# A change to a kernel

A Trainium2 kernel in Tile. Each change is traced through the code before it is run; then its result is given, and at the end why.

## The inputs

From the reference program:

~~~python
D_MODEL = 1024
BATCH = 1
SEQ = 256
DEPTH = 2
GRID_W = 64
CTX_LEN = 256
N_MIXERS = 2
N_A_LAYERS = (DEPTH + 1) // 2
N_B_LAYERS = DEPTH // 2
N_DENSE_LAYERS = (DEPTH + 1) // 2
N_MOE_LAYERS = DEPTH // 2
EPS = 1e-6
NEG_BIG = -1e30
HG_HEADS = 8
HG_DK = 128
HG_DV = D_MODEL // HG_HEADS
HG_FDIM = HG_HEADS * HG_DK
HG_IN_DIM = 3 * HG_FDIM + 2 * D_MODEL
HG_CHUNK = 32
SW_HEADS = 16
SW_KV_HEADS = 4
SW_GROUP = SW_HEADS // SW_KV_HEADS
SW_HEAD_DIM = 64
SW_Q_DIM = SW_HEADS * SW_HEAD_DIM
SW_KV_DIM = SW_KV_HEADS * SW_HEAD_DIM
SW_WINDOW = 128
SW_BLOCK = 128
ROPE_THETA = 10000.0
D_FF = 2816
N_EXPERTS = 8
TOP_K = 2
D_EXPERT = 3584
kernel_name = 'hybrid_hgrn2_swa_moe_diffusion_trunk'
_drawn_inputs = setup_inputs
def setup_inputs(seed: int = 0) -> dict:
    key = jax.random.key(seed)
    ks = jax.random.split(key, 20)
    d = D_MODEL
    nrm = lambda k, shape, s: jax.random.normal(k, shape, jnp.float32) * s
    return {
        'x': nrm(ks[0], (BATCH, SEQ, d), 1.0),
        'c': nrm(ks[1], (BATCH, d), 1.0),
        'ctx': nrm(ks[2], (BATCH, CTX_LEN, d), 1.0),
        'c_ctx': nrm(ks[3], (d,), 1.0),
        'w_mod': nrm(ks[4], (DEPTH, d, 6 * d), 0.5 * d ** -0.5),
        'b_mod': nrm(ks[5], (DEPTH, 6 * d), 0.01),
        'hg_w_in': nrm(ks[6], (N_A_LAYERS, d, HG_IN_DIM), d ** -0.5),
        'hg_lb_logits': nrm(ks[7], (N_A_LAYERS, 2, HG_FDIM), 1.0),
        'hg_norm_w': 1.0 + nrm(ks[8], (N_A_LAYERS, HG_DV), 0.1),
        'hg_w_out': nrm(ks[9], (N_A_LAYERS, d, d), d ** -0.5),
        'sw_w_qkv': nrm(ks[10], (N_B_LAYERS, d, SW_Q_DIM + 2 * SW_KV_DIM), d ** -0.5),
        'sw_q_norm': 1.0 + nrm(ks[11], (N_B_LAYERS, SW_HEAD_DIM), 0.1),
        'sw_k_norm': 1.0 + nrm(ks[12], (N_B_LAYERS, SW_HEAD_DIM), 0.1),
        'sw_sink': nrm(ks[13], (N_B_LAYERS, SW_HEADS), 1.0),
        'sw_w_out': nrm(ks[14], (N_B_LAYERS, SW_Q_DIM, d), SW_Q_DIM ** -0.5),
        'ff_w_gate_up': nrm(ks[15], (N_DENSE_LAYERS, d, 2 * D_FF), d ** -0.5),
        'ff_w_down': nrm(ks[16], (N_DENSE_LAYERS, D_FF, d), D_FF ** -0.5),
        'moe_router': nrm(ks[17], (N_MOE_LAYERS, d, N_EXPERTS), d ** -0.5),
        'moe_w_gate_up': nrm(ks[18], (N_MOE_LAYERS, N_EXPERTS, d, 2 * D_EXPERT), d ** -0.5),
        'moe_w_down': nrm(ks[19], (N_MOE_LAYERS, N_EXPERTS, D_EXPERT, d), D_EXPERT ** -0.5),
    }
def setup_inputs(seed=0):
    import zlib
    import numpy as np
    out = dict(_drawn_inputs(seed))
    spreads = {}
    factors = {'sw_q_norm': 8.0, 'sw_k_norm': 8.0, 'sw_sink': 8.0}
    for name, (base, spread) in spreads.items():
        noise = np.random.default_rng([zlib.crc32(name.encode()), seed]).standard_normal(out[name].shape)
        drawn = base * np.exp(spread * noise) if base else spread * noise
        out[name] = jnp.asarray(drawn.astype(out[name].dtype))
    for name, factor in factors.items():
        out[name] = (out[name] * factor).astype(out[name].dtype)
    return out
~~~

## The kernel

This version passes the check below. Parts that the changes do not touch are left out, as marked.

~~~python
from contextlib import ExitStack
import numpy as np
import concourse.bass as bass
import concourse.tile as tile
from concourse import mybir
F32 = mybir.dt.float32
F32R = mybir.dt.float32r
I32 = mybir.dt.int32
U32 = mybir.dt.uint32
AF = mybir.ActivationFunctionType
ALU = mybir.AluOpType
AX = mybir.AxisListType
PSUM = bass.MemoryType.PSUM
P = 128
D = 1024
KB = D // P
NT = 512
NCTX = 256
EPS = 1e-6
HEADS = 8
LEVELS = (1, 2, 4, 8, 16, 32, 64)
FB = 22
SW_H = 16
NE = 8
DE = 3584
EB = DE // P
EC = DE // 512
BIG = 3.0e38
def view(ap, off, dims):
    return bass.AP(tensor=ap.tensor, offset=ap.offset + off, ap=[list(ap.ap[0])] + [list(d) for d in dims])
class Trunk:
    def __init__(self, tc, ctx, ins, out):
        self.tc, self.nc, self.ins, self.out, self.ctx = tc, tc.nc, ins, out, ctx
        self.const = ctx.enter_context(tc.tile_pool(name="const", bufs=1))
        self.stream = ctx.enter_context(tc.tile_pool(name="stream", bufs=2))
        self.resident = ctx.enter_context(ExitStack())
        self.xp, self.hp, self.work = (self.pool(self.resident, n, "right") for n in ("xp", "hp", "work"))
        self.slots = {"raw": [(self.stream, 3)], "whi": [(self.stream, 2)], "wlo": [(self.stream, 2)]}
        self.turn = {"raw": 0, "whi": 0, "wlo": 0}
    def pool(self, es, name, side=None):
        return es.enter_context(self.tc.tile_pool(name=name, bufs=1, side=side, reuse_waits="tile"))
    def banks(self, es, **tags):
        self.ps = es.enter_context(self.tc.tile_pool(name="ps", bufs=1, space=PSUM, reuse_waits="tile"))
        self.tags = tags
    def bank(self, tag):
        return self.ps.tile([P, NT], F32, name="ps_" + tag, tag=tag, bufs=self.tags[tag])
    def more(self, pool, **bufs):
        for tag, n in bufs.items():
            self.slots[tag].append((pool, n))
            self.turn[tag] = 0
    def slot(self, tag, dtype):
        at = self.turn[tag]
        self.turn[tag] = (at + 1) % sum(n for _, n in self.slots[tag])
        for pool, n in self.slots[tag]:
            if at < n:
                return pool.tile([P, 2048], dtype, name=tag, tag=tag, bufs=n)
            at -= n
    def fewer(self):
        for tag in self.slots:
            self.slots[tag] = self.slots[tag][:1]
            self.turn[tag] = 0
    def raw(self, src, n):
        t = self.slot("raw", F32)
        self.nc.sync.dma_start(t[:, :n], src)
        return t[:, :n]
    def split_into(self, hi, lo, x):
        self.nc.scalar.activation(hi, x, AF.Copy)
        self.nc.vector.tensor_tensor(lo, x, hi.bitcast(F32), op=ALU.subtract)
    def weights(self, src, n):
        r = self.raw(src, n)
        hi, lo = self.slot("whi", F32R), self.slot("wlo", F32R)
        self.split_into(hi[:, :n], lo[:, :n], r)
        return hi[:, :n], lo[:, :n]
    def mm3(self, out, l, r, first, last):
        mm = self.nc.tensor.matmul
        mm(out, l[0], r[0], start=first, stop=False)
        mm(out, l[0], r[1], start=False, stop=False)
        mm(out, l[1], r[0], start=False, stop=last)
    def setup(self):
        nc = self.nc
        c = self.const
        self.ident = c.tile([P, P], F32, name="ident")
        nc.sync.dma_start(self.ident, self.ins["ident"])
        ct = c.tile([P, KB, 2], F32, name="ct")
        nc.sync.dma_start(ct, self.ins["cT"])
        self.x = self.xp.tile([P, KB, NT], F32, name="x")
        for d in range(0, KB, 4):
            nc.sync.dma_start(self.x[:, d:d + 4], self.ins["xT"][:, d:d + 4])
        self.bmod = c.tile([P, 2, 48], F32, name="bmod")
        nc.sync.dma_start(self.bmod, self.ins["bmod"])
        self.ones = c.tile([P, P], F32, name="ones")
        nc.vector.memset(self.ones, 1.0)
        self.cs = c.tile([P, KB, 32], F32, name="cs")
        nc.vector.memset(self.cs, 0.0)
        sg = c.tile([P, KB, 2], F32, name="sg")
        nc.scalar.activation(sg, ct, AF.Sigmoid)
        nc.vector.tensor_tensor(self.cs[:, :, 0:2], ct, sg, op=ALU.mult)
        self.warm = c.tile([P, 2], F32, name="warm")
        nc.vector.memset(self.warm, EPS)
        self.mod = [c.tile([P, 48, 2], F32, name=f"mod{i}") for i in range(2)]
    def modulation(self, cc):
        nc = self.nc
        part = self.bank("a")
        for kh in range(2):
            w = self.raw(self.ins["wmod0"][cc, kh], 2048).rearrange("p (k n) -> p k n", k=4)
            for j in range(4):
                nc.tensor.matmul(part[32 * j:32 * j + 32, :], self.cs[:, kh * 4 + j, :], w[:, j, :],
                                 start=(kh == 0), stop=(kh == 1), tile_position=(0, 32 * j))
        psb = self.work.tile([P, NT], F32, name="psb", tag="w2", bufs=6)
        nc.scalar.copy(psb, part)
        def finish():
            tr = self.bank("a")
            for f in range(4):
                nc.tensor.transpose(tr[:, f * P:(f + 1) * P], psb[:, f * P:(f + 1) * P], self.ident)
            m = self.mod[0][:, cc * 4:cc * 4 + 4, :]
            nc.vector.tensor_reduce(m, tr.rearrange("p (f j m) -> p f m j", f=4, j=4)[:, :, 0:2, :], axis=AX.X, op=ALU.add)
            self.modbias(0, cc * 4, 4)
        return finish
    def modbias(self, layer, f, n):
        m = self.mod[layer][:, f:f + n, :]
        b = self.bmod[:, layer, f:f + n].unsqueeze(2).to_broadcast([P, n, 2])
        self.nc.vector.tensor_tensor(m, m, b, op=ALU.add)
        if f // 8 in (1, 4):
            self.nc.vector.tensor_scalar(m, m, 1.0, None, op0=ALU.add)
    def modulation1(self, c):
        nc = self.nc
        w = self.raw(self.ins["wmod1"][c], 2048).rearrange("p (b k) -> p b k", b=2)
        for b in range(2):
            for who in range(2):
                nc.vector.scalar_tensor_tensor(self.junk, w[:, b], 1.0, self.crow[:, who], op0=ALU.mult, op1=ALU.mult,
                                               accum_out=self.mod[1][:, 2 * c + b, who:who + 1])
        self.modbias(1, 2 * c, 2)
    def mcol(self, layer, part, d, who):
        return self.mod[layer][:, part * 8 + d, who:who + 1]
    def squares(self, d, c0=0):
        nc, w = self.nc, self.work
        n = NT - c0
        sq = w.tile([P, NT], F32, name="sq", tag="w2", bufs=6)
        nc.scalar.activation(sq[:, :n], self.x[:, d, c0:], AF.Square)
        if d == 0:
            self.sqacc = sq
        elif d < KB - 1:
            nc.vector.tensor_tensor(self.sqacc[:, :n], self.sqacc[:, :n], sq[:, :n], op=ALU.add)
        else:
            nc.scalar.activation(self.warm[:, 1:2], self.warm[:, 0:1], AF.Abs_reciprocal_sqrt)
            ssq = self.bank("c")
            nc.tensor.matmul(ssq[:, :n], self.ones, self.sqacc[:, :n], start=True, stop=False)
            nc.tensor.matmul(ssq[:, :n], self.ones, sq[:, :n], start=False, stop=True)
            self.rstd = w.tile([P, NT], F32, name="rstd", tag="w2", bufs=6)
            ms = w.tile([P, NT], F32, name="ms", tag="w2", bufs=6)
            tmp = w.tile([P, NT], F32, name="nt", tag="w2", bufs=6)
            self.rsqrt(self.rstd[:, :n], ssq[:, :n], 1.0 / D, ms[:, :n], tmp[:, :n])
    def rsqrt(self, out, x, scale, ms, tmp):
        nc = self.nc
        nc.scalar.activation(out, x, AF.Abs_reciprocal_sqrt, scale=scale, bias=self.warm[:, 0:1])
        nc.vector.tensor_scalar(ms, x, scale, EPS, op0=ALU.mult, op1=ALU.add)
        nc.vector.tensor_tensor(tmp, out, out, op=ALU.mult)
        nc.vector.scalar_tensor_tensor(tmp, tmp, -0.5, ms, op0=ALU.mult, op1=ALU.mult)
        nc.vector.scalar_tensor_tensor(out, tmp, 1.5, out, op0=ALU.add, op1=ALU.mult)
    def modulated(self, layer, part, c0=0, emit=None):
        nc = self.nc
        n = NT - c0
        if not emit:
            hi = self.hp.tile([P, KB, NT], F32R, name="hhi", tag="hhi")
            lo = self.hp.tile([P, KB, NT], F32R, name="hlo", tag="hlo")
        halves = [(NCTX, NT, 0)] if c0 else [(0, NCTX, 1), (NCTX, NT, 0)]
        for d in range(KB):
            t = self.work.tile([P, NT], F32, name="nrm", tag="w2", bufs=6)
            for a, b, who in halves:
                u = t[:, a - c0:b - c0]
                scale, shift = self.mcol(layer, part + 1, d, who), self.mcol(layer, part, d, who)
                nc.vector.scalar_tensor_tensor(u, self.x[:, d, a:b], scale, self.rstd[:, a - c0:b - c0], op0=ALU.mult, op1=ALU.mult)
                if emit:
                    nc.vector.tensor_scalar(u, u, shift, None, op0=ALU.add)
                else:
                    nc.scalar.activation(hi[:, d, a:b], u, AF.Identity, bias=shift)
                    nc.vector.scalar_tensor_tensor(lo[:, d, a:b], u, shift, hi[:, d, a:b].bitcast(F32), op0=ALU.add, op1=ALU.subtract)
            if emit:
                emit(d, t[:, :n])
        return None if emit else (hi, lo)
    def residual(self, layer, part, d, y, c0=0):
        for a, b, who in ([(NCTX, NT, 0)] if c0 else [(0, NCTX, 1), (NCTX, NT, 0)]):
            self.nc.vector.scalar_tensor_tensor(self.x[:, d, a:b], y[:, a - c0:b - c0], self.mcol(layer, part, d, who),
                                                self.x[:, d, a:b], op0=ALU.mult, op1=ALU.add)
    def hgrn2(self):
        nc, ins = self.nc, self.ins
        with ExitStack() as es:
            self.banks(es, a=5, b=2, c=1)
            done = [self.modulation(cc) for cc in range(4)]
            for f in done:
                f()
            for d in range(KB):
                self.squares(d)
            h = self.modulated(0, 0)
            hw = self.pool(es, "hw")
            masks = hw.tile([P, 5, 32], mybir.dt.uint8, name="masks")
            nc.vector.tensor_copy(masks, self.raw(ins["masks"], 160).rearrange("p (l t) -> p l t", l=5))
            normw = hw.tile([P, P], F32, name="normw")
            nc.sync.dma_start(normw, ins["normw"])
            lg = hw.tile([P, 2, HEADS], F32, name="lg")
            nc.sync.dma_start(lg, ins["lb"])
            ex = hw.tile([P, 2, HEADS], F32, name="lex")
            lb = hw.tile([P, 2, HEADS], F32, name="lbd")
            om = hw.tile([P, 2, HEADS], F32, name="lom")
# ... lines 205 to 208 left out
            nc.vector.tensor_tensor(lb, ex, ex, op=ALU.subtract)
            nc.vector.tensor_scalar(om, lb, -1.0, 1.0, op0=ALU.mult, op1=ALU.add)
            V, G = [None] * 4, [None] * 4
            rT = hw.tile([P, HEADS, NT], F32, name="rT")
            def tok_major(src, c):
                acc = [self.bank("a") for _ in range(2)]
                w = [t.rearrange("p (k n) -> p k n", k=KB) for t in self.weights(src[c], 2048)]
                for i in range(4):
                    for k in range(KB):
                        self.mm3(acc[i // 2][:, i % 2 * 256:i % 2 * 256 + 256], [t[:, k, i * P:(i + 1) * P] for t in h],
                                 [t[:, k, :] for t in w], k == 0, k == KB - 1)
                return acc
            def values(c):
                V[c] = hw.tile([P, 4, 256], F32, name="V", tag="V", bufs=2)
                for i, a in enumerate(tok_major(ins["wv"], c)):
                    nc.scalar.copy(V[c][:, 2 * i:2 * i + 2].rearrange("p a b -> p (a b)"), a)
            def out_gate(c):
                G[c] = hw.tile([P, 4, 256], F32, name="G", tag="G", bufs=2)
                for i, a in enumerate(tok_major(ins["wg"], c)):
                    sg = hw.tile([P, NT], F32, name="gsg", tag="sig", bufs=4)
                    nc.scalar.activation(sg, a, AF.Sigmoid)
                    nc.vector.tensor_tensor(sg, a, sg, op=ALU.mult)
                    nc.gpsimd.tensor_tensor(G[c][:, 2 * i:2 * i + 2].rearrange("p a (h v) -> p (a h) v", h=2),
                                            sg.rearrange("p (h v) -> p h v", h=4),
                                            normw.unsqueeze(1).to_broadcast([P, 4, P]), op=ALU.mult)
            def project(hd):
                acc = [self.bank("a") for _ in range(3)]
                for kh in range(2):
                    w = [t.rearrange("p (k n) -> p k n", k=4) for t in self.weights(ins["whead"][hd, kh], 1536)]
                    for k in range(4):
                        kk = kh * 4 + k
                        for j in range(3):
                            self.mm3(acc[j], [t[:, k, j * P:(j + 1) * P] for t in w], [t[:, kk, :] for t in h], kk == 0, kk == KB - 1)
                return acc
            def gates(hd, acc):
                q = hw.tile([P, NT], F32, name="q", tag="q", bufs=2)
                F = hw.tile([P, 2, NT], F32, name="F", tag="F", bufs=1)
                K = hw.tile([P, 2, NT], F32, name="K", tag="K", bufs=2)
                Q = hw.tile([P, 2, NT], F32, name="Q", tag="Q", bufs=2)
                sg = hw.tile([P, NT], F32, name="qsg", tag="sig", bufs=4)
                nc.scalar.activation(sg, acc[0], AF.Sigmoid)
                nc.vector.tensor_tensor(q, acc[0], sg, op=ALU.mult)
                for dr in range(2):
                    z = acc[1 + dr]
                    nc.scalar.activation(F[:, 1 - dr], z, AF.Sigmoid)
                    kg = hw.tile([P, NT], F32, name="ksg", tag="sig", bufs=4)
                    nc.scalar.activation(kg, z, AF.Sigmoid, scale=-1.0)
                    nc.vector.tensor_scalar(F[:, 1 - dr], F[:, 1 - dr], om[:, dr, hd:hd + 1], lb[:, dr, hd:hd + 1], op0=ALU.mult, op1=ALU.add)
                    for odd in range(2):
                        nc.vector.tensor_scalar(K[:, dr ^ odd, odd::2], kg[:, odd::2], om[:, dr, hd:hd + 1], None, op0=ALU.mult)
                nc.vector.tensor_scalar(F, F, 1e-30, None, op0=ALU.max)
                nc.vector.tensor_tensor(Q, F, q.unsqueeze(1).to_broadcast([P, 2, NT]), op=ALU.mult)
                kk = hw.tile([P, NT], F32, name="kk", tag="sig", bufs=4)
                nc.gpsimd.tensor_tensor(kk, K[:, 0], K[:, 1], op=ALU.add)
                return q, kk, F, K, Q
            def levels(hd, q, kk, T, K, Q):
                S = hw.tile([P, 4, P], F32, name="S", tag="S", bufs=2)
                near = hw.tile([P, 4, 32], F32, name="near", tag="near", bufs=2)
                def blocks(keys, queries, m):
                    sp = self.bank("b")
                    for i in range(4):
                        for j in range(P // m):
                            nc.tensor.matmul(sp[m * j:m * j + m, i * m:(i + 1) * m], keys[:, i * P + m * j:i * P + m * j + m], queries(i, j),
                                             start=True, stop=True, tile_position=(0, m * j))
                    return sp[:, :4 * m].rearrange("p (i t) -> p i t", i=4)
                nc.scalar.copy(near, blocks(kk, lambda i, j: q[:, i * P + 32 * j:i * P + 32 * j + 32], 32))
                A, O = K[:, 0], K[:, 1]
                for li, b in enumerate(LEVELS):
                    L, nb = NT // b, 256 // b
                    if b < 32:
                        sp = blocks(A, lambda i, j: view(Q, i * P + 32 * j, [[2 * b, 16 // b], [NT + b, 2], [1, b]]), 32)
                    else:
                        sp = blocks(A, lambda i, j: Q[:, 1 - j % 2, i * P + b * (j ^ 1):i * P + b * (j ^ 1) + b], b)
                        for j in range(P // b):
                            nc.scalar.copy(S[b * j:b * j + b, :, b * (j ^ 1):b * (j ^ 1) + b], sp[b * j:b * j + b])
                    T2 = hw.tile([P, 2, L // 2], F32, name=f"T{2 * b}", tag=f"T{2 * b}", bufs=1)
                    nc.vector.tensor_tensor(T2, view(T, 0, [[L, 2], [2, nb]]), view(T, 1, [[L, 2], [2, nb]]), op=ALU.mult)
                    A2 = hw.tile([P, NT], F32, name="A", tag="A", bufs=2)
                    if b < 64:
                        h = nb // 2
                        dd = [[4 * b, h], [b, 2], [1, b]]
                        nc.gpsimd.tensor_copy(view(A2, b, dd), view(O, b, dd))
                        nc.vector.tensor_tensor(view(O, b, dd), view(A, b, dd), view(T, 0, [[4, h], [L + 3, 2], [0, b]]), op=ALU.mult)
                        for off, t in ((0, L + 1), (3 * b, 2)):
                            sd = [[4 * b, h], [1, b]]
                            nc.vector.tensor_tensor(view(A2, off, sd), view(A, off, sd), view(T, t, [[4, h], [0, b]]), op=ALU.mult)
                    else:
                        dd = [[P, 4], [1, 64]]
                        nc.gpsimd.tensor_copy(view(A2, 64, dd), view(O, 64, dd))
                        nc.vector.tensor_tensor(view(O, 64, dd), view(A, 64, dd), view(T, 0, [[2, 4], [0, 64]]), op=ALU.mult)
                        nc.vector.tensor_tensor(view(A2, 0, dd), view(A, 0, dd), view(T, L + 1, [[2, 4], [0, 64]]), op=ALU.mult)
                    qc = view(Q, 0, [[2 * b, nb], [NT + b, 2], [1, b]])
                    nc.vector.tensor_tensor(qc, qc, view(T, 1, [[2, nb], [L - 1, 2], [0, b]]), op=ALU.mult)
                    if b < 32:
                        nc.vector.copy_predicated(near, masks[:, li].unsqueeze(1).to_broadcast([P, 4, 32]), sp)
                    if b == 16:
                        for j in range(4):
                            nc.gpsimd.tensor_copy(S[32 * j:32 * j + 32, :, 32 * j:32 * j + 32], near[32 * j:32 * j + 32])
                    A, T = A2, T2
                return S, T, (A, O)
            def states(hd, K, T):
                cols = slice(hd % 2 * P, hd % 2 * P + P)
                st = hw.tile([P, 2, 3, P], F32, name="st", tag="st", bufs=1)
                before = [{}, {}]
                for dr, order in ((0, (0, 1, 2, 3)), (1, (1, 0, 3, 2))):
                    tp = self.bank("c")
                    for j in range(3):
                        i = order[j]
                        nc.tensor.transpose(tp[:, j * P:(j + 1) * P], K[dr][:, i * P:(i + 1) * P], self.ident)
                    kt = hw.tile([P, 3 * P], F32, name="kt", tag="kt", bufs=1)
                    nc.scalar.copy(kt, tp[:, :3 * P])
                    kv = self.bank("c")
                    for j in range(3):
                        nc.tensor.matmul(kv[:, j * P:(j + 1) * P], kt[:, j * P:(j + 1) * P], V[hd // 2][:, order[j], cols], start=True, stop=True)
                    for j in range(3):
                        i = order[j]
                        if j == 0:
                            nc.vector.tensor_copy(st[:, dr, 0], kv[:, :P])
                        else:
                            nc.vector.scalar_tensor_tensor(st[:, dr, j], st[:, dr, j - 1], T[:, 1 - dr, i:i + 1],
                                                           kv[:, j * P:(j + 1) * P], op0=ALU.mult, op1=ALU.add)
                        before[dr][order[j + 1]] = st[:, dr, j]
                return before
            def readout(hd, S, Q, before):
                cols = slice(hd % 2 * P, hd % 2 * P + P)
                v, g = V[hd // 2], G[hd // 2]
                o = self.bank("c")
                for i in range(4):
                    tok = slice(i * P, (i + 1) * P)
                    terms = [(S[:, i], v[:, i, cols])]
                    for dr in range(2):
                        if i in before[dr]:
                            terms.append((Q[:, 1 - dr, tok], before[dr][i]))
                    for n, (l, r) in enumerate(terms):
                        nc.tensor.matmul(o[:, tok], l, r, start=(n == 0), stop=(n == len(terms) - 1))
                ss = hw.tile([P, 4, 4], F32, name="ss", tag="ss", bufs=2)
                sq = hw.tile([P, NT], F32, name="osq", tag="sig", bufs=4)
                for i in range(4):
                    tok = slice(i * P, (i + 1) * P)
                    nc.scalar.activation(sq[:, tok], o[:, tok], AF.Square, accum_out=ss[:, 0, i:i + 1])
                self.rsqrt(ss[:, 1], ss[:, 0], 1.0 / P, ss[:, 2], ss[:, 3])
                tp = self.bank("c")
                for i in range(4):
                    tok = slice(i * P, (i + 1) * P)
                    nc.vector.scalar_tensor_tensor(g[:, i, cols], o[:, tok], ss[:, 1, i:i + 1], g[:, i, cols], op0=ALU.mult, op1=ALU.mult)
                    nc.tensor.transpose(tp[:, tok], g[:, i, cols], self.ident)
                nc.scalar.copy(rT[:, hd], tp)
            done = []
            values(0)
            g = gates(0, project(0))
            acc = project(1)
            for hd in range(HEADS):
                S, T, K = levels(hd, *g)
                Q = g[4]
                if hd % 2 == 0:
                    out_gate(hd // 2)
                if hd < HEADS - 1:
                    g = gates(hd + 1, acc)
                if hd < HEADS - 2:
                    acc = project(hd + 2)
                if hd % 2 and hd < HEADS - 1:
                    values(hd // 2 + 1)
                before = states(hd, K, T)
                for f in done:
                    f()
                done = [self.modulation(cc) for cc in {2: (4,), 3: (5,), 4: (6,), 5: (7,), 6: (8, 9, 10), 7: (11,)}.get(hd, ())]
                readout(hd, S, Q, before)
            for f in done:
                f()
            r = (self.hp.tile([P, KB, NT], F32R, name="rhi", tag="hhi"), self.hp.tile([P, KB, NT], F32R, name="rlo", tag="hlo"))
            for hd in range(HEADS):
                self.split_into(r[0][:, hd], r[1][:, hd], rT[:, hd])
            return r
    def outproj(self, src, r, layer, c0):
        n = NT - c0
        y = [None] * KB
        for cs in ((0, 1), (2,), (3,)):
            ws = [[t.rearrange("p (k n) -> p k n", k=KB) for t in self.weights(src[c], 2048)] for c in cs]
            for ks in (range(KB - 1), (KB - 1,)):
                for c, w in zip(cs, ws):
                    for j in range(2):
                        d = 2 * c + j
                        if ks[0] == 0:
                            y[d] = self.bank("a")[:, :n]
                        for k in ks:
                            self.mm3(y[d], [t[:, k, j * P:(j + 1) * P] for t in w], [t[:, k, :n] for t in r], k == 0, k == KB - 1)
                        if ks[-1] == KB - 1:
                            self.residual(layer, 2, d, y[d], c0)
                            self.squares(d, c0)
    def dense(self, r):
        nc, ins = self.nc, self.ins
        with ExitStack() as es:
            self.banks(es, a=7, c=1)
            fw = self.pool(es, "fw")
            self.more(fw, raw=2)
            self.outproj(ins["hgout"], r, 0, 0)
            h = self.modulated(0, 3)
            self.crow = fw.tile([P, 2, D], F32, name="crow")
            self.junk = fw.tile([P, D], F32, name="junk")
            for who in range(2):
                row = ins["crow"][who]
                nc.sync.dma_start(self.crow[:, who], bass.AP(tensor=row.tensor, offset=row.offset, ap=[[0, P], [1, D]]))
                nc.scalar.activation(self.crow[:, who], self.crow[:, who], AF.Silu)
            groups = [range(0, 8), range(8, 16), range(16, FB)]
            for g, blocks in enumerate(groups):
                acts = []
                for f in blocks:
                    w = [t.rearrange("p (k n) -> p k n", k=KB) for t in self.weights(ins["ffgu"][f], 2048)]
                    gu = [self.bank("a") for _ in range(2)]
                    for k in range(KB):
                        for j in range(2):
                            self.mm3(gu[j], [t[:, k, j * P:(j + 1) * P] for t in w], [t[:, k, :] for t in h], k == 0, k == KB - 1)
                    sg = fw.tile([P, NT], F32, name="sg", tag="sg", bufs=2)
                    nc.scalar.activation(sg, gu[0], AF.Silu)
                    nc.vector.tensor_tensor(sg, gu[1], sg, op=ALU.mult)
                    hi = fw.tile([P, NT], F32R, name="ahi", tag="ahi", bufs=12)
                    lo = fw.tile([P, NT], F32R, name="alo", tag="alo", bufs=12)
                    self.split_into(hi, lo, sg)
                    acts.append((hi, lo))
                    if f > 0:
                        self.modulation1(f - 1)
                nb = len(acts)
                for c in range(4):
                    w = [t.rearrange("p (k n) -> p k n", k=nb) for t in self.weights(ins["ffd"][g, c][:, :nb * 256], nb * 256)]
                    if g == 1 and c < 3:
                        self.modulation1(FB - 1 + c)
                    for j in range(2):
                        d = 2 * c + j
                        y = self.bank("a")
                        for k in range(nb):
                            self.mm3(y, [t[:, k, j * P:(j + 1) * P] for t in w], acts[k], k == 0, k == nb - 1)
                        self.residual(0, 5, d, y)
                        if g == len(groups) - 1:
                            self.squares(d)
            self.fewer()
    def attention(self):
        nc, ins = self.nc, self.ins
        with ExitStack() as es:
            self.banks(es, a=4, t=2, c=2)
            h = self.modulated(1, 0)
            aw = self.pool(es, "aw")
            self.more(aw, raw=3)
            cst = aw.tile([P, 4, 256], F32, name="cst")
            nc.sync.dma_start(cst, ins["attc"])
# ... lines 453 to 455 left out
            vec = aw.tile([P, 20], F32, name="vec")
            nc.sync.dma_start(vec, ins["attv"])
            qnw, knw, sink = vec[:, 0:1], vec[:, 1:2], vec[:, 4:20]
            nsink = aw.tile([P, 16], F32, name="nsink")
            nc.vector.tensor_scalar(nsink, sink, -1.0, None, op0=ALU.mult)
            def normed(ps, out, w, lat):
                n = NT
                raw = aw.tile([P, NT], F32, name="qkraw", tag="qkraw", bufs=2)
                sq = aw.tile([P, NT], F32, name="qksq", tag="qksq", bufs=2)
                for i, p in enumerate(ps):
                    m = n // len(ps)
                    nc.scalar.copy(raw[:, i * m:(i + 1) * m], p)
                    nc.scalar.activation(sq[:, i * m:(i + 1) * m], p, AF.Square)
                ss = self.bank("c")
                nc.tensor.matmul(ss, bd, sq, start=True, stop=True)
                rs = aw.tile([P, NT], F32, name="qkrs", tag="qkrs", bufs=2)
                ms = aw.tile([P, NT], F32, name="qkms", tag="qkms", bufs=2)
# ... lines 473 to 484 left out
            K = aw.tile([P, 2, NT], F32, name="K")
            V = aw.tile([P, 4, 256], F32, name="V")
            Q = aw.tile([P, KB, 256], F32, name="Q")
# ... lines 488 to 506 left out
            oh = self.hp.tile([P, KB, NT], F32R, name="ohi", tag="hhi")
            ol = self.hp.tile([P, KB, NT], F32R, name="olo", tag="hlo")
            def scores(j, i):
                out = []
                for half in range(2):
# ... lines 512 to 517 left out
                    st = aw.tile([P, 8], F32, name="st", tag="st", bufs=6)
# ... lines 519 to 521 left out
                    p = aw.tile([P, NT], F32, name="p", tag="p", bufs=5)
# ... lines 523 to 529 left out
            def turned(ps):
                out = []
                for half, p in enumerate(ps):
                    tp = self.bank("t")
                    for t in range(4):
                        nc.tensor.transpose(tp[:, t * P:(t + 1) * P], p[:, t * P:(t + 1) * P], self.ident)
                    pt = aw.tile([P, NT], F32, name="pt", tag="pt", bufs=4)
                    nc.scalar.copy(pt, tp)
                    out.append(pt)
                return out
            ob = [None]
            def values(j, i, pts):
                if i == 0:
                    ob[0] = self.bank("c")
                for t in range(4):
                    for half in range(2):
                        kv = 2 * (j // 4) + half
                        nc.tensor.matmul(ob[0][64 * half:64 * half + 64, i * P:(i + 1) * P], V[:, t, kv * 64:(kv + 1) * 64],
                                         pts[half][:, t * P:(t + 1) * P], start=(t == 0), stop=(t == 3), tile_position=(0, 64 * half))
                if i == 1:
                    self.split_into(oh[:, j, :256], ol[:, j, :256], ob[0][:, :256])
            units = [(j, i) for j in range(KB) for i in range(2)]
            soft, turn = {}, {}
            for n in range(len(units) + 2):
                if n < len(units):
                    soft[n] = scores(*units[n])
                if 0 < n <= len(units):
                    turn[n - 1] = turned(soft.pop(n - 1))
                if n > 1:
                    values(*units[n - 2], turn.pop(n - 2))
            self.fewer()
            return oh, ol
    def experts(self, o):
        nc, tc, ins = self.nc, self.tc, self.ins
        with ExitStack() as es:
            self.banks(es, a=5, b=2, c=1)
            ew = self.pool(es, "ew")
            self.more(ew, raw=1)
            self.outproj(ins["swout"], o, 1, NCTX)
            cst = ew.tile([P, 3, P], F32, name="moec")
            nc.sync.dma_start(cst, ins["moec"])
            tri, iota, lt = cst[:, 0], cst[:, 1], cst[:, 2, :64].rearrange("p (a b) -> p a b", a=8)
            rt = ew.tile([P, KB, NE], F32, name="rt")
            nc.sync.dma_start(rt, ins["router"])
            th = ew.tile([P, 2, D], F32R, name="th")
            tl = ew.tile([P, 2, D], F32R, name="tl")
            acc = ew.tile([P, 2, D], F32, name="acc")
            lg = [self.bank("b"), self.bank("b")]
            def emit(d, t):
                tp = self.bank("a")
                for i in range(2):
                    nc.tensor.matmul(lg[i][:, :NE], t[:, i * P:(i + 1) * P], rt[:, d], start=(d == 0), stop=(d == KB - 1))
                    nc.tensor.transpose(tp[:, i * P:(i + 1) * P], t[:, i * P:(i + 1) * P], self.ident)
                    nc.tensor.transpose(tp[:, (2 + i) * P:(3 + i) * P], self.x[:, d, NCTX + i * P:NCTX + (i + 1) * P], self.ident)
                cols = slice(d * P, (d + 1) * P)
                h2 = tp[:, :256].rearrange("p (i n) -> p i n", i=2)
                nc.scalar.activation(th[:, :, cols], h2, AF.Copy)
                nc.vector.tensor_tensor(tl[:, :, cols], h2, th[:, :, cols].bitcast(F32), op=ALU.subtract)
                nc.scalar.copy(acc[:, :, cols], tp[:, 256:].rearrange("p (i n) -> p i n", i=2))
            self.modulated(1, 3, NCTX, emit)
            gf = ew.tile([P, D], F32, name="gf")
            for c in range(2):
                dg = self.work.tile([P, NT], F32, name="dg", tag="w2", bufs=6)
# ... lines 593 to 597 left out
            logit = ew.tile([P, 2, NE], F32, name="logit")
# ... lines 599 to 602 left out
            cmp = ew.tile(sh, F32, name="cmp")
            eq = ew.tile(sh, F32, name="eq")
            rank = ew.tile([P, 2, NE], F32, name="rank")
# ... lines 606 to 610 left out
            sel = ew.tile([P, 3, 2, NE], F32, name="sel")
# ... lines 612 to 614 left out
            top = ew.tile([P, 4, 2], F32, name="top")
            pick = ew.tile([P, 2, NE], F32, name="pick")
# ... lines 617 to 619 left out
            mx = ew.tile([P, 2], F32, name="mx")
# ... lines 621 to 626 left out
            gate = ew.tile([P, 2, NE], F32, name="gate")
# ... lines 628 to 637 left out
            slot = ew.tile([P, 2, 2, NE], F32, name="slot")
# ... lines 639 to 641 left out
            most = ew.tile([P, 2], F32, name="most")
            nc.vector.reduce_max(most[:, 0:1], pp[:, 2 * NE:3 * NE], axis=AX.X)
            mosti = ew.tile([P, 1], I32, name="mosti")
# ... lines 645 to 647 left out
            def gather(e, over):
                hot = ew.tile([P, 2, P], F32R, name="hot", tag="hot", bufs=2)
                for i in range(2):
                    nc.vector.tensor_scalar(hot[:, i], iota, slot[:, over, i, e:e + 1], None, op0=ALU.is_equal)
                xe = [ew.tile([P, KB, P], F32R, name="xe" + n, tag="xe" + n, bufs=2) for n in "hl"]
# ... lines 653 to 663 left out
                hotT = ew.tile([P, 2 * P], F32R, name="hotT", tag="hotT", bufs=2)
                nc.scalar.activation(hotT, tp[:, :2 * P], AF.Copy)
                return xe, hotT
            def up(e, c, xe):
# ... lines 668 to 674 left out
                sg = ew.tile([P, NT], F32, name="esg", tag="esg", bufs=2)
# ... lines 676 to 680 left out
                hi = ew.tile([P, NT], F32R, name="eahi", tag="eahi", bufs=2)
                lo = ew.tile([P, NT], F32R, name="ealo", tag="ealo", bufs=2)
                self.split_into(hi, lo, t)
                return hi, lo
            def down(e, c, act, y):
                for q in range(2):
                    w = [t.rearrange("p (k n) -> p k n", k=2) for t in self.weights(ins["moed"][e, c, q], 2048)]
                    for k in range(2):
                        f = 2 * q + k
                        for n in range(2):
                            self.mm3(y[n], [t[:, f * P:(f + 1) * P] for t in act], [t[:, k, n * NT:(n + 1) * NT] for t in w],
                                     c == 0 and f == 0, c == EC - 1 and f == 3)
            def scatter(e, hotT, y):
                for n in range(2):
                    cols = slice(n * NT, (n + 1) * NT)
                    yg = ew.tile([P, NT], F32, name="yg", tag="yg", bufs=2)
                    nc.vector.tensor_tensor(yg, y[n], gf[:, cols], op=ALU.mult)
                    hi = ew.tile([P, NT], F32R, name="yhi", tag="yhi", bufs=2)
                    lo = ew.tile([P, NT], F32R, name="ylo", tag="ylo", bufs=2)
# ... lines 700 to 705 left out
            def run(over):
                work = [(e, c) for e in range(NE) for c in range(EC)]
                ready, left, y = gather(0, over), None, None
                for e, c in work + [(NE, 0)]:
# ... lines 710 to 719 left out
                    if e < NE:
                        left = (e, c, act, now[1])
                        if c == EC - 3 and e < NE - 1:
                            ready = gather(e + 1, over)
                for i in range(2):
                    nc.sync.dma_start(self.out[0, i * P:(i + 1) * P, :], acc[:, i])
            run(0)
            n = nc.values_load(mosti[0:1, 0:1], min_val=0, max_val=2 * P)
            with tc.If(n > P):
                run(1)
    def run(self):
        self.setup()
        r = self.hgrn2()
        self.dense(r)
        o = self.attention()
        self.experts(o)
def layout(inp):
    f = lambda n: np.asarray(inp[n], np.float32) if np.asarray(inp[n]).dtype == np.float32 else np.asarray(inp[n])
    ca = np.ascontiguousarray
    a = {}
    x, cx = f("x")[0], f("ctx")[0]
    a["xT"] = ca(np.concatenate([cx, x], 0).T.reshape(KB, P, NT).transpose(1, 0, 2))
    a["cT"] = ca(np.stack([f("c")[0], f("c_ctx")], 1).reshape(KB, P, 2).transpose(1, 0, 2))
    a["wmod0"] = ca(f("w_mod")[0].reshape(2, 4, P, 12, 512).transpose(3, 0, 2, 1, 4)).reshape(12, 2, P, 2048)
    a["wmod1"] = ca(f("w_mod")[1].reshape(D, 24, 2, P).transpose(1, 3, 2, 0)).reshape(24, P, 2048)
    a["crow"] = ca(np.stack([f("c")[0], f("c_ctx")]))
    a["bmod"] = ca(f("b_mod").reshape(2, 48, P).transpose(2, 0, 1))
    wi = f("hg_w_in")[0].reshape(2, 4, P, 5, D)
    hd = wi[:, :, :, [0, 2, 3]].reshape(2, 4, P, 3, HEADS, P)
    a["whead"] = ca(hd.transpose(4, 0, 2, 1, 3, 5)).reshape(HEADS, 2, P, 1536)
    for n, j in (("wv", 1), ("wg", 4)):
        a[n] = ca(wi[:, :, :, j].reshape(KB, P, 4, 256).transpose(2, 1, 0, 3)).reshape(4, P, 2048)
    a["lb"] = ca(f("hg_lb_logits")[0].reshape(2, HEADS, P).transpose(2, 0, 1))
    a["normw"] = ca(np.broadcast_to(f("hg_norm_w")[0], (P, P)))
    a["hgout"] = ca(f("hg_w_out")[0].reshape(KB, P, 4, 256).transpose(2, 1, 0, 3)).reshape(4, P, 2048)
    a["ident"] = np.eye(P, dtype=np.float32)
    s = np.arange(P)
    t = np.arange(32)
    m = [(s[:, None] % 32 // (2 * b) == t[None] // (2 * b)) & (s[:, None] % 32 // b != t[None] // b) for b in LEVELS[:5]]
    a["masks"] = ca(np.stack(m, 1).astype(np.float32)).reshape(P, 160)
    gu = f("ff_w_gate_up")[0].reshape(KB, P, 2, FB, P)
    a["ffgu"] = ca(gu.transpose(3, 1, 0, 2, 4)).reshape(FB, P, 2048)
    dn = np.zeros((24, P, D), np.float32)
    dn[:FB] = f("ff_w_down")[0].reshape(FB, P, D)
    a["ffd"] = ca(dn.reshape(3, 8, P, 4, 256).transpose(0, 3, 2, 1, 4)).reshape(3, 4, P, 2048)
    heads = np.array([[2 * (j // 4) * 4 + j % 4, (2 * (j // 4) + 1) * 4 + j % 4] for j in range(KB)])
    wq = f("sw_w_qkv")[0]
    q = wq[:, :D].reshape(D, SW_H, 64)[:, heads.ravel()].reshape(KB, P, 4, 256)
    a["swq"] = ca(q.transpose(2, 1, 0, 3)).reshape(4, P, 2048)
    a["swk"] = ca(wq[:, D:D + 256].reshape(KB, P, 256).transpose(1, 0, 2)).reshape(P, 2048)
    a["swv"] = ca(wq[:, D + 256:].reshape(KB, P, 256).transpose(1, 0, 2)).reshape(P, 2048)
# ... lines 771 to 773 left out
    vec[:, 0] = np.tile(f("sw_q_norm")[0], 2)
    vec[:, 1] = np.tile(f("sw_k_norm")[0], 2)
# ... lines 776 to 781 left out
    ang = np.tile(np.concatenate([row, row, col, col], 1), (1, 2)).T
# ... lines 783 to 802 left out
def kernel(**inputs):
    import concourse.bacc as bacc
    from concourse.bass_utils import run_bass_kernel_spmd
    nc = bacc.Bacc("TRN2", target_bir_lowering=False, num_devices=1)
    arrays = layout(inputs)
    ins = {n: nc.dram_tensor(n, a.shape, mybir.dt.from_np(a.dtype), kind="ExternalInput").ap() for n, a in arrays.items()}
    out = nc.dram_tensor("out", (1, 256, D), F32, kind="ExternalOutput").ap()
    with tile.TileContext(nc) as tc, ExitStack() as ctx:
        Trunk(tc, ctx, ins, out).run()
    r = run_bass_kernel_spmd(nc, [arrays], core_ids=[0])
    return r.results[0]["out"]
~~~

## The check

Each version is built for the chip and then run in the instruction-level simulator with its race detector on. The run must end, and the outputs must be finite and agree with the reference within bounds. A version can fail by a data race, a semaphore race, a deadlock, NaN or inf, wrong values, a read of memory that it has not written, or a refusal by the build. The simulator fills memory that was never written with NaN and refuses most reads of bytes that still belong to an earlier tile. Tile gives a tile its slot at its first write; tiles of one tag take their slots in the order in which the code first writes them, while other ready work may be reordered; a deadlock over slots is found when the kernel is built.

## Change 1, to the kernel above

~~~diff
--- before.py
+++ after.py
@@ -26,6 +26,8 @@
 EB = DE // P
 EC = DE // 512
 BIG = 3.0e38
+PE_MOD1 = (4, 5, 10, 11)
+DVE_MOD1 = tuple(c for c in range(24) if c // 2 not in PE_MOD1)
 def view(ap, off, dims):
     return bass.AP(tensor=ap.tensor, offset=ap.offset + off, ap=[list(ap.ap[0])] + [list(d) for d in dims])
 class Trunk:
@@ -98,23 +100,23 @@
         self.warm = c.tile([P, 2], F32, name="warm")
         nc.vector.memset(self.warm, EPS)
         self.mod = [c.tile([P, 48, 2], F32, name=f"mod{i}") for i in range(2)]
-    def modulation(self, cc):
+    def modulation(self, layer, cc, tag="a"):
         nc = self.nc
-        part = self.bank("a")
+        part = self.bank(tag)
         for kh in range(2):
-            w = self.raw(self.ins["wmod0"][cc, kh], 2048).rearrange("p (k n) -> p k n", k=4)
+            w = self.raw(self.ins["wmod0"][cc, kh] if layer == 0 else self.ins["wmod1"][PE_MOD1.index(cc), kh], 2048).rearrange("p (k n) -> p k n", k=4)
             for j in range(4):
                 nc.tensor.matmul(part[32 * j:32 * j + 32, :], self.cs[:, kh * 4 + j, :], w[:, j, :],
                                  start=(kh == 0), stop=(kh == 1), tile_position=(0, 32 * j))
         psb = self.work.tile([P, NT], F32, name="psb", tag="w2", bufs=6)
         nc.scalar.copy(psb, part)
         def finish():
-            tr = self.bank("a")
+            tr = self.bank(tag)
             for f in range(4):
                 nc.tensor.transpose(tr[:, f * P:(f + 1) * P], psb[:, f * P:(f + 1) * P], self.ident)
-            m = self.mod[0][:, cc * 4:cc * 4 + 4, :]
+            m = self.mod[layer][:, cc * 4:cc * 4 + 4, :]
             nc.vector.tensor_reduce(m, tr.rearrange("p (f j m) -> p f m j", f=4, j=4)[:, :, 0:2, :], axis=AX.X, op=ALU.add)
-            self.modbias(0, cc * 4, 4)
+            self.modbias(layer, cc * 4, 4)
         return finish
     def modbias(self, layer, f, n):
         m = self.mod[layer][:, f:f + n, :]
@@ -122,9 +124,10 @@
         self.nc.vector.tensor_tensor(m, m, b, op=ALU.add)
         if f // 8 in (1, 4):
             self.nc.vector.tensor_scalar(m, m, 1.0, None, op0=ALU.add)
-    def modulation1(self, c):
+    def modulation1(self, n):
         nc = self.nc
-        w = self.raw(self.ins["wmod1"][c], 2048).rearrange("p (b k) -> p b k", b=2)
+        c = DVE_MOD1[n]
+        w = self.raw(self.ins["wmod1t"][n], 2048).rearrange("p (b k) -> p b k", b=2)
         for b in range(2):
             for who in range(2):
                 nc.vector.scalar_tensor_tensor(self.junk, w[:, b], 1.0, self.crow[:, who], op0=ALU.mult, op1=ALU.mult,
@@ -136,16 +139,17 @@
         nc, w = self.nc, self.work
         n = NT - c0
         sq = w.tile([P, NT], F32, name="sq", tag="w2", bufs=6)
-        nc.scalar.activation(sq[:, :n], self.x[:, d, c0:], AF.Square)
         if d == 0:
             self.sqacc = sq
-        elif d < KB - 1:
-            nc.vector.tensor_tensor(self.sqacc[:, :n], self.sqacc[:, :n], sq[:, :n], op=ALU.add)
-        else:
+        if d == KB - 1:
             nc.scalar.activation(self.warm[:, 1:2], self.warm[:, 0:1], AF.Abs_reciprocal_sqrt)
+        for a, b in ([(c0, NT)] if c0 or d < KB - 1 else [(0, NCTX), (NCTX, NT)]):
+            nc.scalar.activation(sq[:, a - c0:b - c0], self.x[:, d, a:b], AF.Square)
+            if d:
+                nc.vector.tensor_tensor(self.sqacc[:, a - c0:b - c0], self.sqacc[:, a - c0:b - c0], sq[:, a - c0:b - c0], op=ALU.add)
+        if d == KB - 1:
             ssq = self.bank("c")
-            nc.tensor.matmul(ssq[:, :n], self.ones, self.sqacc[:, :n], start=True, stop=False)
-            nc.tensor.matmul(ssq[:, :n], self.ones, sq[:, :n], start=False, stop=True)
+            nc.tensor.matmul(ssq[:, :n], self.ones, self.sqacc[:, :n], start=True, stop=True)
             self.rstd = w.tile([P, NT], F32, name="rstd", tag="w2", bufs=6)
             ms = w.tile([P, NT], F32, name="ms", tag="w2", bufs=6)
             tmp = w.tile([P, NT], F32, name="nt", tag="w2", bufs=6)
@@ -157,14 +161,16 @@
         nc.vector.tensor_tensor(tmp, out, out, op=ALU.mult)
         nc.vector.scalar_tensor_tensor(tmp, tmp, -0.5, ms, op0=ALU.mult, op1=ALU.mult)
         nc.vector.scalar_tensor_tensor(out, tmp, 1.5, out, op0=ALU.add, op1=ALU.mult)
-    def modulated(self, layer, part, c0=0, emit=None):
+    def modulated(self, layer, part, c0=0, emit=None, blocks=range(KB), h=None):
         nc = self.nc
         n = NT - c0
-        if not emit:
+        if h:
+            hi, lo = h
+        elif not emit:
             hi = self.hp.tile([P, KB, NT], F32R, name="hhi", tag="hhi")
             lo = self.hp.tile([P, KB, NT], F32R, name="hlo", tag="hlo")
         halves = [(NCTX, NT, 0)] if c0 else [(0, NCTX, 1), (NCTX, NT, 0)]
-        for d in range(KB):
+        for d in blocks:
             t = self.work.tile([P, NT], F32, name="nrm", tag="w2", bufs=6)
             for a, b, who in halves:
                 u = t[:, a - c0:b - c0]
@@ -186,12 +192,12 @@
         nc, ins = self.nc, self.ins
         with ExitStack() as es:
             self.banks(es, a=5, b=2, c=1)
-            done = [self.modulation(cc) for cc in range(4)]
+            for d in range(KB):
+                self.squares(d)
+            done = [self.modulation(0, cc) for cc in (0, 2)]
             for f in done:
                 f()
-            for d in range(KB):
-                self.squares(d)
-            h = self.modulated(0, 0)
+            h = self.modulated(0, 0, blocks=range(4))
             hw = self.pool(es, "hw")
             masks = hw.tile([P, 5, 32], mybir.dt.uint8, name="masks")
             nc.vector.tensor_copy(masks, self.raw(ins["masks"], 160).rearrange("p (l t) -> p l t", l=5))
@@ -218,6 +224,25 @@
                         self.mm3(acc[i // 2][:, i % 2 * 256:i % 2 * 256 + 256], [t[:, k, i * P:(i + 1) * P] for t in h],
                                  [t[:, k, :] for t in w], k == 0, k == KB - 1)
                 return acc
+            def begin():
+                va = [self.bank(t) for t in "aabb"]
+                V[0] = hw.tile([P, 4, 256], F32, name="V", tag="V", bufs=2)
+                acc = [self.bank("a") for _ in range(3)]
+                for kh in range(2):
+                    wv = [t.rearrange("p (k n) -> p k n", k=4) for t in self.weights(ins["wv"][0][:, kh * 1024:(kh + 1) * 1024], 1024)]
+                    if kh:
+                        self.modulated(0, 0, blocks=range(4, KB), h=h)
+                    for i in range(4):
+                        for k in range(4):
+                            kk = kh * 4 + k
+                            self.mm3(va[i][:, :256], [t[:, kk, i * P:(i + 1) * P] for t in h], [t[:, k, :] for t in wv], kk == 0, kk == KB - 1)
+                    project(0, (kh,), acc)
+                    if not kh:
+                        for cc in (1, 3):
+                            self.modulation(0, cc, "c")()
+                for i in range(4):
+                    nc.scalar.copy(V[0][:, i], va[i][:, :256])
+                return acc
             def values(c):
                 V[c] = hw.tile([P, 4, 256], F32, name="V", tag="V", bufs=2)
                 for i, a in enumerate(tok_major(ins["wv"], c)):
@@ -231,9 +256,9 @@
                     nc.gpsimd.tensor_tensor(G[c][:, 2 * i:2 * i + 2].rearrange("p a (h v) -> p (a h) v", h=2),
                                             sg.rearrange("p (h v) -> p h v", h=4),
                                             normw.unsqueeze(1).to_broadcast([P, 4, P]), op=ALU.mult)
-            def project(hd):
-                acc = [self.bank("a") for _ in range(3)]
-                for kh in range(2):
+            def project(hd, khs=(0, 1), acc=None):
+                acc = acc or [self.bank("a") for _ in range(3)]
+                for kh in khs:
                     w = [t.rearrange("p (k n) -> p k n", k=4) for t in self.weights(ins["whead"][hd, kh], 1536)]
                     for k in range(4):
                         kk = kh * 4 + k
@@ -354,8 +379,7 @@
                     nc.tensor.transpose(tp[:, tok], g[:, i, cols], self.ident)
                 nc.scalar.copy(rT[:, hd], tp)
             done = []
-            values(0)
-            g = gates(0, project(0))
+            g = gates(0, begin())
             acc = project(1)
             for hd in range(HEADS):
                 S, T, K = levels(hd, *g)
@@ -371,7 +395,7 @@
                 before = states(hd, K, T)
                 for f in done:
                     f()
-                done = [self.modulation(cc) for cc in {2: (4,), 3: (5,), 4: (6,), 5: (7,), 6: (8, 9, 10), 7: (11,)}.get(hd, ())]
+                done = [self.modulation(0, 4 + hd)] if hd < 6 else []
                 readout(hd, S, Q, before)
             for f in done:
                 f()
@@ -402,6 +426,8 @@
             fw = self.pool(es, "fw")
             self.more(fw, raw=2)
             self.outproj(ins["hgout"], r, 0, 0)
+            for f in [self.modulation(0, cc) for cc in (10, 11)]:
+                f()
             h = self.modulated(0, 3)
             self.crow = fw.tile([P, 2, D], F32, name="crow")
             self.junk = fw.tile([P, D], F32, name="junk")
@@ -425,13 +451,11 @@
                     lo = fw.tile([P, NT], F32R, name="alo", tag="alo", bufs=12)
                     self.split_into(hi, lo, sg)
                     acts.append((hi, lo))
-                    if f > 0:
+                    if 0 < f <= len(DVE_MOD1):
                         self.modulation1(f - 1)
                 nb = len(acts)
                 for c in range(4):
                     w = [t.rearrange("p (k n) -> p k n", k=nb) for t in self.weights(ins["ffd"][g, c][:, :nb * 256], nb * 256)]
-                    if g == 1 and c < 3:
-                        self.modulation1(FB - 1 + c)
                     for j in range(2):
                         d = 2 * c + j
                         y = self.bank("a")
@@ -445,6 +469,8 @@
         nc, ins = self.nc, self.ins
         with ExitStack() as es:
             self.banks(es, a=4, t=2, c=2)
+            for f in [self.modulation(1, cc) for cc in (4, 5)]:
+                f()
             h = self.modulated(1, 0)
             aw = self.pool(es, "aw")
             self.more(aw, raw=3)
@@ -566,6 +592,8 @@
             ew = self.pool(es, "ew")
             self.more(ew, raw=1)
             self.outproj(ins["swout"], o, 1, NCTX)
+            for f in [self.modulation(1, cc) for cc in (10, 11)]:
+                f()
             cst = ew.tile([P, 3, P], F32, name="moec")
             nc.sync.dma_start(cst, ins["moec"])
             tri, iota, lt = cst[:, 0], cst[:, 1], cst[:, 2, :64].rearrange("p (a b) -> p a b", a=8)
@@ -741,7 +769,8 @@
     a["xT"] = ca(np.concatenate([cx, x], 0).T.reshape(KB, P, NT).transpose(1, 0, 2))
     a["cT"] = ca(np.stack([f("c")[0], f("c_ctx")], 1).reshape(KB, P, 2).transpose(1, 0, 2))
     a["wmod0"] = ca(f("w_mod")[0].reshape(2, 4, P, 12, 512).transpose(3, 0, 2, 1, 4)).reshape(12, 2, P, 2048)
-    a["wmod1"] = ca(f("w_mod")[1].reshape(D, 24, 2, P).transpose(1, 3, 2, 0)).reshape(24, P, 2048)
+    a["wmod1"] = ca(f("w_mod")[1].reshape(2, 4, P, 12, 512)[:, :, :, PE_MOD1].transpose(3, 0, 2, 1, 4)).reshape(4, 2, P, 2048)
+    a["wmod1t"] = ca(f("w_mod")[1].reshape(D, 24, 2, P)[:, DVE_MOD1].transpose(1, 3, 2, 0)).reshape(16, P, 2048)
     a["crow"] = ca(np.stack([f("c")[0], f("c_ctx")]))
     a["bmod"] = ca(f("b_mod").reshape(2, 48, P).transpose(2, 0, 1))
     wi = f("hg_w_in")[0].reshape(2, 4, P, 5, D)
~~~

### Trace

1. Hunks in order.
   - `PE_MOD1`, `DVE_MOD1`: new tuples.
   - `modulation(layer, cc, tag)`: weights from `wmod0` or `wmod1`, bank tag selectable, writes `mod[layer]`.
   - `modulation1(n)`: reads `wmod1t[n]`, block `DVE_MOD1[n]`.
   - `squares`: the last block is split in halves and added to `sqacc`; one ones-matmul in bank c.
   - `modulated`: new `blocks` and `h`.
   - `hgrn2`: squares come first, then modulation 0 and 2, then blocks 0 to 3.
   - `begin()`: banks a, a, b, b plus three a; c for modulation 1 and 3; V slot 0.
   - `project(hd, khs, acc)`; the loop does modulation 4+hd for hd<6.
   - `dense`, `attention`, `experts`: two extra modulations each.
   - `layout`: reshaped `wmod1`, new `wmod1t`.

2. Which columns does each modulation fill? `DVE_MOD1` keeps c with c//2 outside {4,5,10,11}: 0..7 and 12..19, which is 16 values. `if 0 < f <= len(DVE_MOD1)` gives n = 0..15, all covered. c fills columns 2c and 2c+1, so DVE fills 0..15 and 24..39. cc=4,5 fill 16..23 and cc=10,11 fill 40..47. All 48 columns of layer 1 have one writer.

3. Is each column written before its reader?
   - Layer 1 parts 0 and 1 (0..15) come from `dense`, before `modulated(1, 0)`.
   - Part 2 (16..23) is written at the head of `attention`; its reader is `residual(layer, 2, ...)` in the experts' `outproj`.
   - Parts 3 and 4 come from `dense`.
   - Part 5 is written after that `outproj`, ahead of `gf`. The lines filling `dg` are left out, but they stand later.
   - Layer 0: cc 0 and 2 fill shift 0..3 and scale 8..11, which `blocks=range(4)` needs. cc 1 and 3 fill 4..7 and 12..15, called in the kh=0 trip before the kh=1 `modulated`.
   - hd 0..5 give cc 4..9, each finished an iteration later, the last at hd=6. `residual(0,2)` needs 4 and 5, `modulated(0,3)` needs 6..9. 10 and 11 come in `dense` before `residual(0, 5, ...)`.

   The +1 test `f // 8 in (1, 4)` is true for f=8, 12, 32 and 36, and false for 16, 20, 40 and 44, as each part needs.

4. Do the host arrays match? `reshape(2,4,P,12,512)[:, :, :, PE_MOD1]` puts a sequence index on axis 3 and gives (2,4,P,4,512). The transpose (3,0,2,1,4) gives (4,2,P,4,512), then (4,2,P,2048). `self.ins["wmod1"][PE_MOD1.index(cc), kh]` selects [P,2048], seen as k=4 by 512. `reshape(D,24,2,P)[:, DVE_MOD1]` gives (D,16,2,P), transposed to (16,P,2,D). The name `wmod1t` reaches `ins` through `arrays.items()`. Both shapes agree.

5. Does `squares` sum the same thing? At d=0 the loop is one range and `if d:` is false, so `sqacc` holds x². d=1..6 add a full range. At d=7 with c0=0 the ranges are 0..256 and 256..512; each is squared, then added. With c0=256 the range is (256,512) and the slices are 0..256. The one matmul reads the finished `sqacc` with start and stop. In the old code block 7 was added in PSUM; the sum is equal up to rounding.

6. Tag w2, six slots. `sqacc` lives across seven `sq`; then `rstd`, `ms`, `nt`, two `psb`, four `nrm`, two `psb`, four `nrm`. `rstd` now stays live into `begin`. Does a later tile have to take the slot of `rstd`? The old sequence had already kept `rstd` alive past eight `nrm`, more than six tiles, so slots come from those that are free. Only `rstd` is long-lived here; each `psb` frees after its four transposes, each `nrm` after its block. In the loop one `psb` lives over an iteration where before there were up to three. No cycle is met.

7. PSUM in `begin`. Tags a=5, b=2, c=1. `va` takes two a and two b; `acc` takes three a: five a, two b. The four earlier a tiles (parts and `tr` of cc 0 and 2) are released by `scalar.copy(psb, part)` and the reduce, both ahead. First writes run va[0], va[1], then acc, in code order per tag. Does the c tag block? `ssq` is released by `rsqrt`'s reads. Then part(1), its copy to `psb`, tr(1), part(3), tr(3) take turns in the one c bank, in this order because `self.modulation(0, cc, "c")()` finishes at once. The PE order is consistent: each `tr` needs `psb`, whose copy needs only the part matmuls. No wait goes backwards.

8. Accumulation groups. Each `va[i][:, :256]` owns its bank, so the `start` at kk==0 clears only its own bits; the Trainium skill's PSUM page says the clear spans the bank and the quadrants written. The group stays open while other banks are used, and kk=4..7 resume with start false. `acc[j]` likewise: `project(0, (kh,), acc)` passes the list, so no fresh banks are taken. `part` uses four quadrants of one bank, one group each, with start at kh=0; groups in different quadrants are independent by the same page.

9. Is h read before it is written? kh=0 uses kk 0..3, written by `blocks=range(4)`. kh=1 uses kk 4..7, written by `self.modulated(0, 0, blocks=range(4, KB), h=h)` before those matmuls; `hi, lo = h` reuses the same tiles. `levels` assigns its own local `h`, so the closure is untouched. The first whole-h reader is `project(1)`, after `begin`. `project` is bound before `begin()` is called.

10. Weight slices: `wv[0][:, kh*1024:...]` with n=1024 and k=4 gives 256 columns per k, and the host order is k-major, so kh=1 holds k 4..7. The whi/wlo order is wv0, whead0, wv1, whead1 over two slots: wv1 waits for wv0's matmuls, which depend only on blocks 0..3. Raw slots free after the splits or the modulation matmuls. Nothing here waits on a later load.

11. After `begin`: V[0] is copied from four banks to `V[0][:, i]` [P,256], all 1024 columns. Then `gates(0)` reads `acc`, and `project(1)` takes three a: two from `va`, one or more from `acc`. `levels` finds the b banks free. V copies are on ScalarE, which may read PSUM.

12. Banks elsewhere. `dense` has a=7 and needs parts and `tr` of 10 and 11, after `outproj`'s y tiles are read. `attention` has a=4: exactly two parts and two `tr`, each releasable anyway. `experts` has a=5 after `outproj`. `self.cs` and `self.ident` are in the const pool, still alive. In the head loop the modulation part takes one a beside `acc`'s three, less than the earlier three parts at hd=6.

13. SBUF grows nowhere: no new tile and no larger shape. The new operands are float32 matmuls, transposes and copies of forms already used; no GPSIMD operand touches PSUM.

14. Weighing. No fault was found. The riskiest new access is the kh=1 matmuls in `begin` reading h blocks 4..7, with all five a and both b banks in use; the `modulated(..., blocks=range(4, KB), h=h)` line before them and the immediate `()` on the c-bank modulation close it. Left over is scheduling pressure on w2 and PSUM slots, in which no cycle appeared. The forecast is a pass.

Verdict before the run: it passes the check (chance of passing: 88 in 100).

### Result

The version passed the check.

## Why change 1 passed

A near version deadlocked:

~~~text
DeadlockException: Deadlock detected!
Tile ps_a_329 (needed by I-332, InstMatmult from kernel.py::109) is waiting for a slot of tag 'a' of pool 'ps' (bufs=5); all of that tag's slots are held by ps_a_225, ps_a_226, ps_a_230, ps_a_231, ps_a_232.
Tile raw_351 (needed by I-352, InstDMACopy from kernel.py::66) is waiting for a slot of tag 'raw' (without tag= or offset=, a tile's tag is its name) of pool 'stream' (bufs=3); all of that tag's slots are held by raw_330, raw_336, raw_345.
If the tiles on a line above must be live at the same time, raise bufs= for their tag or give some of them another tag.
  line 839, in kernel: with tile.TileContext(nc) as tc, ExitStack() as ctx:
~~~

From that version to this one:

~~~diff
--- before.py
+++ after.py
@@ -101,7 +101,7 @@
         nc.vector.memset(self.warm, EPS)
         self.mod = [c.tile([P, 48, 2], F32, name=f"mod{i}") for i in range(2)]
-    def modulation(self, layer, cc):
+    def modulation(self, layer, cc, tag="a"):
         nc = self.nc
-        part = self.bank("a")
+        part = self.bank(tag)
         for kh in range(2):
             w = self.raw(self.ins["wmod0"][cc, kh] if layer == 0 else self.ins["wmod1"][PE_MOD1.index(cc), kh], 2048).rearrange("p (k n) -> p k n", k=4)
@@ -112,5 +112,5 @@
         nc.scalar.copy(psb, part)
         def finish():
-            tr = self.bank("a")
+            tr = self.bank(tag)
             for f in range(4):
                 nc.tensor.transpose(tr[:, f * P:(f + 1) * P], psb[:, f * P:(f + 1) * P], self.ident)
@@ -239,6 +239,6 @@
                     project(0, (kh,), acc)
                     if not kh:
-                        for f in [self.modulation(0, cc) for cc in (1, 3)]:
-                            f()
+                        for cc in (1, 3):
+                            self.modulation(0, cc, "c")()
                 for i in range(4):
                     nc.scalar.copy(V[0][:, i], va[i][:, :256])
~~~

The tightest place is the first trip of `begin`. `va = [self.bank(t) for t in "aabb"]` and `acc = [self.bank("a") for _ in range(3)]` take all five a banks and both b banks. They free only after the second trip, when V is copied and `gates` reads `acc`. That trip needs h blocks 4 to 7, hence modulations 1 and 3. Those must therefore get a bank from outside a and b. `self.modulation(0, cc, "c")()` uses the one c bank: `ssq` has left it, and each part frees it with `nc.scalar.copy(psb, part)` before the next tile.

The near version took these banks from a. Its message fits: ps_a_329 waits at the modulation matmul, and the holders are five, most likely ps_a_225 and ps_a_226 from `va` and ps_a_230, ps_a_231 and ps_a_232 from `acc`. They wait for h, h for the modulation, the modulation for a bank. The raw line follows from this: raw_330, raw_336 and raw_345 are likely weights of the blocked modulations. The rule, one slot per live tile of a tag, comes from the message.

The trace in hindsight. The forecast was right. Step 7 decided it: it counted five a and two b tiles and followed part and `tr` through c.

Step 14 also credits "the immediate `()`". The call is needed, since `finish` writes the columns that the second `modulated` reads, but it is the tag "c" that removes the cycle; the copy to `psb` frees each part before the next, so building both parts first should also fit one c bank (not run).

Step 13 is false in "The new operands are float32 matmuls": those of `mm3` in `begin` read F32R tiles, while the modulation matmuls and the ones-matmul of `squares` are F32.

Step 3 placed the `dg` lines, which are left out, by their position alone. The pass settles the w2 and bank pressure left open in step 14 for the build and simulator; nothing was run on a chip.

To carry over. When work is moved between the halves of an accumulation that stays open, count the banks held per tag, and check that whatever produces the second half's operands takes its banks from a tag that those accumulators do not fill.
